# A change to a kernel

A Trainium2 kernel in raw Bass. Each change is traced through the code before it is run; then its result is given, and at the end why.

## The inputs

From the reference program:

~~~python
D_MODEL = 1024
BATCH = 1
SEQ = 512
DEPTH = 2
CTX_LEN = 256
GRID_W = 64
HEAD_DIM = 64
N_MIXERS = 4
GROUP_WIDTH = D_MODEL // N_MIXERS
GROUP_HEADS = GROUP_WIDTH // HEAD_DIM
Q_BLOCK = 128
MLA_NOPE = HEAD_DIM
MLA_ROPE = HEAD_DIM // 2
MLA_V = HEAD_DIM
MLA_KV_RANK = D_MODEL // 8
SWA_KV_HEADS = GROUP_HEADS // 2
SWA_WINDOW = 128
SWA_BLOCK = 128
NA_KH = 8
NA_KW = 16
NA_QB_W = 16
NA_KB_W = NA_QB_W + NA_KW
RET_CHUNK = 128
PEER_HEADS = 8
PEER_NKEYS = 128
PEER_EXPERTS = PEER_NKEYS * PEER_NKEYS
PEER_TOPK = 16
PEER_DKEY = 256
PEER_TOKEN_BLOCK = 128
ADA_CHUNKS = 6
ROPE_BASE = 10000.0
EPS = 1e-6
NEG_INF = -1e30
IN_SPLITS = (
    GROUP_HEADS * (MLA_NOPE + MLA_ROPE),
    MLA_KV_RANK,
    MLA_ROPE,
    GROUP_HEADS * HEAD_DIM,
    SWA_KV_HEADS * HEAD_DIM,
    SWA_KV_HEADS * HEAD_DIM,
    GROUP_WIDTH,
    GROUP_WIDTH,
    GROUP_WIDTH,
    GROUP_WIDTH,
    GROUP_WIDTH,
    GROUP_WIDTH,
    GROUP_WIDTH,
    GROUP_WIDTH,
)
def setup_inputs(seed: int = 0) -> dict:
    key = jax.random.key(seed)
    ks = jax.random.split(key, 26)
    f32 = jnp.float32
    L, D, H = DEPTH, D_MODEL, GROUP_HEADS
    nrm = lambda k, shape, s: jax.random.normal(k, shape, f32) * s
    gain = lambda k, shape: 1.0 + 0.02 * jax.random.normal(k, shape, f32)
    decay0 = jnp.asarray(np.log(2.0 ** (5 + np.arange(H)) - 1.0), f32)
    return {
        "x": nrm(ks[0], (BATCH, SEQ, D), 1.0),
        "c": nrm(ks[1], (BATCH, D), 1.0),
        "ctx": nrm(ks[2], (BATCH, CTX_LEN, D), 1.0),
        "c_ctx": nrm(ks[3], (D,), 1.0),
        "ada_w": nrm(ks[4], (L, D, ADA_CHUNKS * D), 0.5 * D ** -0.5),
        "ada_b": nrm(ks[5], (L, ADA_CHUNKS * D), 0.01),
        "norm_mix_g": gain(ks[6], (L, D)),
        "w_in": nrm(ks[7], (L, D, IN_WIDTH), D ** -0.5),
        "mla_kv_norm_g": gain(ks[8], (L, MLA_KV_RANK)),
        "mla_w_ukv": nrm(ks[9], (L, MLA_KV_RANK, H * (MLA_NOPE + MLA_V)), MLA_KV_RANK ** -0.5),
        "swa_sink": nrm(ks[10], (L, H), 0.5),
        "na_rpb": nrm(ks[11], (L, H, 2 * NA_KH - 1, 2 * NA_KW - 1), 0.1),
        "ret_decay_f": decay0 + nrm(ks[12], (L, H), 0.1),
        "ret_decay_b": decay0 + nrm(ks[13], (L, H), 0.1),
        "ret_gn_f": gain(ks[14], (L, GROUP_WIDTH)),
        "ret_gn_b": gain(ks[15], (L, GROUP_WIDTH)),
        "mix_beta": gain(ks[16], (L, D)),
        "w_out": nrm(ks[17], (L, D, D), D ** -0.5),
        "norm_ffn_g": gain(ks[18], (L, D)),
        "peer_wq": nrm(ks[19], (L, D, PEER_HEADS * PEER_DKEY), D ** -0.5),
        "peer_k1": nrm(ks[20], (L, PEER_NKEYS, PEER_DKEY // 2), (PEER_DKEY // 2) ** -0.5),
        "peer_k2": nrm(ks[21], (L, PEER_NKEYS, PEER_DKEY // 2), (PEER_DKEY // 2) ** -0.5),
        "peer_u": nrm(ks[22], (L, PEER_EXPERTS, D), D ** -0.5),
        "peer_v": nrm(ks[23], (L, PEER_EXPERTS, D), 0.5),
        "final_norm_g": gain(ks[24], (D,)),
    }
def setup_inputs(seed=0):
    import zlib
    import numpy as np
    out = dict(_drawn_inputs(seed))
    spreads = {}
    factors = {'ada_b': 2.798,
     'norm_mix_g': 4.054,
     'mla_kv_norm_g': 8.0,
     'swa_sink': 8.0,
     'na_rpb': 8.0,
     'ret_gn_f': 7.492,
     'ret_gn_b': 7.307,
     'mix_beta': 5.813,
     'norm_ffn_g': 24.704,
     'final_norm_g': 8.216}
    for name, (base, spread) in spreads.items():
        noise = np.random.default_rng([zlib.crc32(name.encode()), seed]).standard_normal(out[name].shape)
        drawn = base * np.exp(spread * noise) if base else spread * noise
        out[name] = jnp.asarray(drawn.astype(out[name].dtype))
    for name, factor in factors.items():
        out[name] = (out[name] * factor).astype(out[name].dtype)
    return out
~~~

## The kernel

This version passes the check below. Parts that the changes do not touch are left out, as marked.

~~~python
from contextlib import ExitStack
import numpy as np
import concourse.bass as bass
from concourse import mybir
F32 = mybir.dt.float32
U32 = mybir.dt.uint32
ALU = mybir.AluOpType
ACT = mybir.ActivationFunctionType
AX = mybir.AxisListType.X
P = 128
D = 1024
KD = D // P
LAYERS = 2
NCTX, NLAT = 256, 512
TILES = (NCTX + NLAT) // P
CT = NCTX // P
TOK = NCTX + NLAT
HEADS, HD = 4, 64
# ... lines 19 to 29 left out
ADA_CHUNKS = 6 * D // CH
MOD_FIRST = 4
MOD_BEFORE_FFN = ((7, 8), (9,), (), (), (), ())
MOD_EARLY = (2, 5, 7, 10)
MOD_BETWEEN = ((4, 5, 6), (7,), (8,), (9,), (10,), (11,))
PH, NKEYS, TOPK = 8, 128, 16
SLOTS = PH * TOPK
# ... lines 37 to 45 left out
BATCH = 2
# ... lines 47 to 49 left out
def na_mask():
    out = np.zeros((4, P, ROWS, 32), np.float32)
    p = np.arange(P)
    for j, cb in enumerate(col_starts()):
# ... lines 54 to 97 left out
        before = self.n
# ... lines 99 to 103 left out
def attention_items(kind, layer):
    items = []
    for t in range(CT if layer == LAYERS - 1 else 0, TILES):
# ... lines 107 to 118 left out
def first_layer_counts():
    c = {}
    for value, names in (
        (TILES, "c0 c0r c1 c1r c4 c4e c5 c5d c5e ckn ckr cks kd qe qt rke rkt sqe sqt u vme vmm "
                "ge gx gr gv oc inner osq pfb rg rm ro ry rye ryt topk stg xa xf"),
# ... lines 124 to 132 left out
        (16 * 2, "nt rtab gt gt2"),
# ... lines 134 to 149 left out
def att_base(kind, layer):
    per = [HEADS * TILES, HEADS * (TILES - CT)]
    return 3 * per[0] * layer + ("mla", "swa", "na").index(kind) * per[layer]
def nb_(which, layer):
    return 2 * TILES * layer + TILES * which
def width(spans):
    return sum(w for _, w in spans)
def build(nc, a, out):
    ctx = ExitStack()
    with ctx:
# ... lines 160 to 162 left out
        def S(name):
            if name not in sems:
                sems[name] = ctx.enter_context(nc.semaphore(name))
            return sems[name]
        xs = sb("xs", [P, TILES, D])
        hT = sb("hT", [P, KD, TOK])
        yT = sb("yT", [P, KD, TOK])
        wring = sb("wring", [P, WRING, GROUP_K, CH])
        ident = sb("ident", [P, P])
# ... lines 172 to 183 left out
        eps = sb("eps", [P, 1])
        ones = sb("ones", [P, 2])
        stat = sb("stat", [P, 4, 8])
# ... lines 187 to 189 left out
        ps = ctx.enter_context(nc.psum_tensor("ps", [P, 8, 512], F32))
# ... lines 191 to 211 left out
        rq = view(0, [2, TOK]); rk = view(6 * K, [2, TOK]); rkr = view(12 * K, [TILES, GW])
# ... lines 213 to 217 left out
        gates = view(42 * K, [2, D]); hrow = view(62 * K, [2, D]); junk = view(70 * K, [D])
# ... lines 219 to 223 left out
        uvr = view(0, [UVRING, 2 * D])
# ... lines 225 to 232 left out
        mod_late = tuple(hflat[:, i * D:(i + 1) * D].rearrange("p (a b) -> p a b", b=CH) for i in range(2))
        def mod_place(M, c):
            rows, bias = (mrow, adab) if M == 0 else mod_early if c < MOD_EARLY[-1] else mod_late
            return rows[:, c % 2, :], bias[:, c % 2, :]
        h2 = yT[:, :, :].rearrange("p a b -> p (a b)").rearrange("p (t d) -> p t d", d=D)
        norm_tables = ((h2[:, 0:4, :], h2[:, 4, :]), (view(0, [4, D]), view(16 * K, [D])))
        xt = hflat[:, 0:D]; gjunk = hflat[:, D:2 * D]; gtab = hflat[:, 2 * D:4 * D].rearrange("p (a b) -> p a b", b=D)
        dg = hflat[:, 4 * D:5 * D].rearrange("p (a b) -> p a b", b=P)
        small = hflat[:, 5 * D:6 * D]
# ... lines 242 to 249 left out
        def B(name, layer):
            return counts[name] if layer else 0
        scores_d = nc.dram_tensor("scores", (TILES, P, 2 * PH, NKEYS), F32, kind="Internal").ap()
        mods = nc.dram_tensor("mods", (LAYERS, 2, 6 * D), F32, kind="Internal").ap()
        block = ctx.enter_context(nc.Block())
        LAST = LAYERS - 1
        first_out = [0, CT]
        @block.sync
        def _(sp):
# ... lines 259 to 279 left out
            sp.dma_start(ident[:, :], a["c_ident"]).then_inc(S("in"), 16)
            sp.dma_start(xs[:, 0:CT, :], a["ctx"].rearrange("(t p) d -> p t d", p=P)).then_inc(S("in"), 16)
            sp.dma_start(xs[:, CT:TILES, :], a["x"].rearrange("(t p) d -> p t d", p=P)).then_inc(S("in"), 16)
# ... lines 283 to 289 left out
            for L in range(LAYERS):
                made = TILES - first_out[L]
                stream = [(a["w_in"][L], col, name, count, split) for col, name, count, split in (
                    (C_QCKV, "c0", TILES, True), (C_SWA, "c1", TILES, True), (C_NAQK, "c2", 4, False),
                    (C_NAV_RQ, "c3", 4, False), (C_RKV, "c4", TILES, True), (C_GATE, "c5", made, True))]
                after = {}
                if L < LAST:
# ... lines 297 to 300 left out
                for i, chunk in enumerate(stream):
# ... lines 302 to 304 left out
                if L < LAST:
# ... lines 306 to 313 left out
            for t in range(TILES - CT):
                sp.wait_ge(S("fin"), t + 1)
                sp.dma_start(out[t * P:(t + 1) * P, :], xs[:, CT + t, :]).then_inc(S("out"), 16)
            sp.wait_ge(S("out"), 16 * (TILES - CT))
        @block.tensor
        def _(pe):
# ... lines 320 to 328 left out
            def rows_chunk(L, tiles, ready, between=None, ctx_from=0, free=None):
                for half in range(2):
                    g = take(1)
                    for kk in range(GROUP_K):
                        k = half * GROUP_K + kk
                        for i, t in enumerate(tiles):
                            if k == 0 and free:
                                pe.wait_ge(free[0], free[1] + i + 1)
                            c0 = ctx_from if L == LAST and t < CT else 0
                            m = pe.matmul(ps[:, t, c0:CH], hT_or_y[0][:, k, t * P:(t + 1) * P],
                                          wring[:, g % WRING, kk, c0:CH], start=(k == 0), stop=(k == KD - 1))
                            if k == KD - 1 and t != tiles[-1]:
                                m.then_inc(ready, 1)
                    if half == 0:
                        m.then_inc(S("w_half"), 1)
                        if between:
                            between()
                m.then_inc(ready, 1)
            hT_or_y = [hT]
            for L in range(LAYERS):
# ... lines 349 to 362 left out
                if L:
                    pe.wait_ge(S("layer"), L)
# ... lines 365 to 368 left out
                def norm_transposes(tag, tiles, rows, between=None):
                    for i, t in enumerate(tiles):
# ... lines 371 to 375 left out
                        for k in range(KD):
                            m = pe.transpose(ps[:, 2 * (i % 2) + k // 4, (k % 4) * P:(k % 4 + 1) * P],
                                             rows(i, t)[:, k * P:(k + 1) * P], ident[:, :])
# ... lines 379 to 389 left out
                rows_chunk(L, range(TILES), S("c0"), ctx_from=384)
                pe.wait_ge(S("kre"), B("kre", L) + 1)
                for t in range(lo, TILES):
# ... lines 393 to 397 left out
                    for h in range(HEADS):
                        m = pe.transpose(ps[0:MLA_QK, 6 + t % 2, h * P:(h + 1) * P],
                                         prow[:, t % 3, h * MLA_QK:(h + 1) * MLA_QK], ident[:, :])
# ... lines 401 to 403 left out
                for t in range(TILES):
                    m = pe.transpose(ps[0:MLA_QK, 6 + t // 4, (t % 4) * P:(t % 4 + 1) * P], krrow[:, t, :], ident[:, :])
                m.then_inc(S("krt"), 1)
                pe.wait_ge(S("ckn"), B("ckn", L) + TILES)
                for t in range(TILES):
                    m = pe.transpose(ps[:, 4 + t // 4, (t % 4) * P:(t % 4 + 1) * P], ckv[:, t, :], ident[:, :])
# ... lines 410 to 427 left out
                rows_chunk(L, range(TILES), S("c1"), ctx_from=GW)
                for t in range(TILES):
# ... lines 430 to 434 left out
                    for b in range(2 if t >= lo else 0):
                        pe.transpose(ps[:, 6 + t % 2, b * P:(b + 1) * P],
                                     prow[:, t % 3, b * P:(b + 1) * P],
                                     ident[:, :])
                    pe.transpose(ps[:, 6 + t % 2, 2 * P:3 * P], prow[:, t % 3, GW:GW + P],
                                 ident[:, :]).then_inc(S("sqt"), 1)
                pe.wait_ge(S("sqe"), B("sqe", L) + TILES)
                def attention(kind):
# ... lines 443 to 470 left out
                    def turn(i):
# ... lines 472 to 475 left out
                        for b in range(w // P):
                            m = pe.transpose(ps[:, 4 + b // 4, (b % 4) * P:(b % 4 + 1) * P],
                                             pr[:, i % 2, b * P:(b + 1) * P], ident[:, :])
                        m.then_inc(S("a_t"), 1)
                    def values(i):
# ... lines 481 to 499 left out
                        for b, v in enumerate(rows):
# ... lines 501 to 503 left out
                    def turn_y(j):
                        pe.wait_ge(S("a_y"), ab + HEADS * (j + 1))
                        for b in range(2):
                            m = pe.transpose(ps[:, 7, b * P:(b + 1) * P], yr[:, j % 2, b * P:(b + 1) * P], ident[:, :])
# ... lines 508 to 530 left out
                for b in range(4):
                    if b % 2 == 0:
                        g = take(1)
                    for k in range(KD):
                        m = pe.matmul(ps[:, b, :], by_columns(g)[:, k, b % 2 * P:(b % 2 + 1) * P], hT[:, k, NCTX:TOK], start=(k == 0), stop=(k == KD - 1))
                    for k in range(KD if lo == 0 or b < 2 else 0):
                        m = pe.matmul(ps[:, 4 + b, 0:NCTX], by_columns(g)[:, k, b % 2 * P:(b % 2 + 1) * P],
                                      hT[:, k, 0:NCTX], start=(k == 0), stop=(k == KD - 1))
                    m.then_inc(S("c3"), 1)
                pe.wait_ge(S("c3e"), B("c3e", L) + 4)
                for v in range(9):
                    if v >= 2:
                        pe.wait_ge(S("vne"), B("vne", L) + v - 1)
                    first = v * P if v < CT else NCTX + HD * (v - CT)
                    for b in range(2):
                        m = pe.transpose(ps[:, 6 + v % 2, b * P:(b + 1) * P], pr[:, b, first:first + P], ident[:, :])
                    m.then_inc(S("vnt"), 1)
# ... lines 548 to 569 stand in the diff
                                          rv[:, t, b * P:(b + 1) * P], start=True, stop=True)
                    m.then_inc(S("u"), 1)
                if L < LAST:
                    modulation(L + 1, range(MOD_EARLY[0], MOD_EARLY[1]))
                    pe.wait_ge(S("mrow"), B("mrow", L + 1) + MOD_EARLY[1])
                pe.wait_ge(S("st"), B("st", L) + 1)
                pe.wait_ge(S("qd"), B("qd", L) + 4)
                def turn_out(j):
                    pe.wait_ge(S("ry"), B("ry", L) + j + 1)
                    if j >= 2:
                        pe.wait_ge(S("rye"), B("rye", L) + j - 1)
                    for b in range(2):
                        m = pe.transpose(ps[:, 6 + j % 2, b * P:(b + 1) * P], on[:, j % 3, b * P:(b + 1) * P], ident[:, :])
                    m.then_inc(S("ryt"), 1)
                for i in range(n + 1):
                    if i < n:
                        t = tiles[i]
# ... lines 587 to 616 left out
                rows_chunk(L, tiles, S("op"), last_outputs)
                if L < LAST:
                    modulation(L + 1, range(MOD_EARLY[1], MOD_EARLY[2]))
                rows_chunk(L, tiles, S("op"), free=(S("og"), B("og", L)))
                hT_or_y[0] = hT
                pe.wait_ge(S("og"), B("og", L) + 2 * len(tiles))
                norm_transposes(1, tiles, lambda i, t: h2[:, t, :],
                                None if L == LAST else lambda i: modulation(L + 1, MOD_BEFORE_FFN[i]))
# ... lines 625 to 652 left out
                                  qTb[:, j % 2, t * P:(t + 1) * P], keysT[:, j % 2, :], start=True, stop=True)
                m.then_inc(S("fs"), 1)
                if L < LAST:
                    pe.wait_ge(S("fse"), B("fse", L) + 2 * PH)
                    modulation(L + 1, range(MOD_EARLY[3], ADA_CHUNKS))
                pe.wait_ge(S("fse"), B("fse", L) + 2 * PH)
                with pe.Fori(0, len(tiles)) as i:
                    pe.wait_ge(S("stg"), B("stg", L) + i + 1)
                    for s in range(SLOTS):
                        pe.wait_ge(S("dg"), B("dg", L) + SLOTS * i + s + 1)
                        for h in range(2):
                            m = pe.matmul(ps[:, h, :], dg[:, s % 8, :], uvr[:, s % UVRING, D + 512 * h:D + 512 * h + 512],
                                          start=(s == 0), stop=(s == SLOTS - 1))
                        m.then_inc(S("em"), 1)
        @block.scalar
        def _(act):
# ... lines 669 to 674 stand in the diff
                tiles = list(range(lo, TILES))
                if L:
                    act.wait_ge(S("layer"), L)
                def load_bias(M, c):
                    act.dma_start(mod_place(M, c)[1][0:1, :], a["ada_b"][M:M + 1, c * CH:(c + 1) * CH]).then_inc(S(f"ab{c % 2}"), 16)
                def modulation(M, chunks, end):
                    for c in chunks:
                        act.wait_ge(S("mps"), B("mps", M) + c + 1)
                        if c + 2 < end:
                            load_bias(M, c + 2)
                        if c >= 2:
                            act.wait_ge(S(f"ms{c % 2}"), B(f"ms{c % 2}", M) + 16 * (c // 2))
                        nc.scalar.activation(mod_place(M, c)[0][0:2, :], ps[0:2, 6 + c % 2, :], ACT.Copy).then_inc(S("mrow"), 1)
                        act.wait_ge(S("mrow"), B("mrow", M) + c + 1)
                        act.dma_start(mods[M, :, c * CH:(c + 1) * CH], mod_place(M, c)[0][0:2, :]).then_inc(S(f"ms{c % 2}"), 16)
                def squares(tag, tiles):
                    act.wait_ge(S("eps"), 1)
                    for i, t in enumerate(tiles):
                        if tag:
                            act.wait_ge(S("xo"), B("xo", L) + len(tiles) + i + 1)
                        nc.scalar.activation(junk, xs[:, t, :], ACT.Square, accum_out=stat[:, 0, t:t + 1]).then_inc(S("n_sq"), 1)
                        act.wait_ge(S("n_sq"), nb_(tag, L) + i + 1)
                        nc.scalar.activation(stat[:, 1, t:t + 1], stat[:, 0, t:t + 1], ACT.Sqrt, scale=1.0 / D, bias=eps[:, 0:1]).then_inc(S("n_rt"), 1)
                def load_tables(M, tag, chunks):
# ... lines 699 to 701 left out
                    for s in range(2):
                        for w, c in ((0, 3 * tag + 1), (1, 3 * tag)):
                            act.dma_start(tabs[:, 2 * s + w, :], mods[M, s:s + 1, c * D:(c + 1) * D].partition_broadcast(P).rearrange("a b c -> a (b c)")).then_inc(S("n_tab"), 16)
                    g = a["norm_ffn_g"] if tag else a["norm_mix_g"]
                    act.dma_start(gain, g[M:M + 1, :].partition_broadcast(P).rearrange("a b c -> a (b c)")).then_inc(S("n_tab"), 16)
# ... lines 707 to 713 left out
                def norm(tag, tiles, between=None):
                    for i, t in enumerate(tiles):
# ... lines 716 to 749 left out
                nc.scalar.activation(stat[:, 1, 0:TILES], stat[:, 0, 0:TILES], ACT.Sqrt, scale=1.0 / P, bias=eps[:, 0:1]).then_inc(S("ckq"), 1)
# ... lines 751 to 756 left out
                def sq_out(t):
                    act.wait_ge(S("sqt"), B("sqt", L) + t + 1)
                    if t >= lo:
                        nc.scalar.activation(sq[:, :, t * P:(t + 1) * P], ps[:, 6 + t % 2, 0:2 * P].rearrange("p (b q) -> p b q", q=P), ACT.Copy, scale=0.125)
# ... lines 761 to 775 left out
                def attention(kind):
# ... lines 777 to 779 left out
                    def y_out(j):
# ... lines 781 to 783 left out
                        for b in range(2):
# ... lines 785 to 791 left out
                            m = nc.scalar.activation(dst, src, ACT.Copy, scale=beta[:, kb + b:kb + b + 1])
                        m.then_inc(S("a_ye"), 1)
                    for i in range(N + 3):
                        if i < N:
# ... lines 796 to 800 left out
                            if kind == "swa":
                                nc.scalar.activation(att[:, 3, c:c + 1], smallw[:, items[i][1]:items[i][1] + 1], ACT.Exp, bias=att[:, 1, c:c + 1])
                            nc.scalar.activation(pr[:, i % 2, 0:w], ps[:, 2 * (i % 2):2 * (i % 2) + 2, :].rearrange("p a b -> p (a b)")[:, 0:w],
                                                 ACT.Exp, scale=MLA_SCALE if kind == "mla" else 1.0,
                                                 bias=att[:, 1, c:c + 1], accum_out=att[:, 2, c:c + 1]).then_inc(S("a_exp"), 1)
# ... lines 806 to 811 left out
                for b in range(4):
                    act.wait_ge(S("c2"), B("c2", L) + b + 1)
                    dst, s = (nq, 0.125) if b < 2 else (nk, 1.0)
                    m = nc.scalar.activation(by_strip(dst[:, b % 2, NCTX:TOK]), ps[:, b, :].rearrange("p (r s c) -> p r s c", r=ROWS, c=8), ACT.Copy, scale=s)
                    if lo == 0 or b >= 2:
                        m = nc.scalar.activation(dst[:, b % 2, 0:NCTX], ps[:, 4 + b, 0:NCTX], ACT.Copy, scale=s)
# ... lines 818 to 832 left out
                for t in range(TILES):
                    act.wait_ge(S("c4"), B("c4", L) + t + 1)
                    nc.scalar.activation(rkr[:, t, :], ps[:, t, 0:GW], ACT.Copy, scale=0.125)
                    nc.scalar.activation(rv[:, t, :], ps[:, t, GW:2 * GW], ACT.Copy).then_inc(S("c4e"), 1)
                dec = smallw[:, 4:16]
                act.wait_ge(S("dabs"), B("dabs", L) + 1)
                nc.scalar.activation(rsm[:, 12:24], rsm[:, 0:12], ACT.Exp, scale=-1.0).then_inc(S("dex"), 1)
                act.wait_ge(S("dex"), B("dex", L) + 1)
                nc.scalar.activation(rsm[:, 24:36], rsm[:, 12:24], ACT.Ln, bias=1.0).then_inc(S("dln"), 1)
                act.wait_ge(S("lg"), B("lg", L) + 1)
                nc.scalar.activation(rsm[:, 56:64], rsm[:, 48:56], ACT.Exp).then_inc(S("kd8"), 1)
                nc.scalar.activation(rsm[:, 0:4], rsm[:, 44:48], ACT.Exp, scale=float(P)).then_inc(S("cd"), 1)
                act.wait_ge(S("rtab"), B("rtab", L) + 32)
                for d in range(2):
                    for h in range(HEADS):
                        c = 36 + 4 * d + h
                        nc.scalar.activation(dt_[:, d, h, :], rtab[:, d, :], ACT.Exp, scale=rsm[:, c:c + 1]).then_inc(S("dt"), 1)
                for b in range(2):
                    for d in range(2):
                        c = 44 + 2 * b + d
                        nc.scalar.activation(qdt[:, b, d, :], ptab[:, d * P:(d + 1) * P], ACT.Exp, scale=rsm[:, c:c + 1]).then_inc(S("qdt"), 1)
                for t in range(TILES):
                    act.wait_ge(S("rkt"), B("rkt", L) + t + 1)
                    nc.scalar.activation(rk[:, :, t * P:(t + 1) * P], ps[:, 6 + t % 2, 0:2 * P].rearrange("p (b q) -> p b q", q=P), ACT.Copy).then_inc(S("rke"), 1)
                if L < LAST:
                    load_bias(L + 1, 0)
                    load_bias(L + 1, 1)
                for i, t in enumerate(tiles):
                    act.wait_ge(S("c5"), B("c5", L) + i + 1)
                    nc.scalar.activation(gate[:, t, :], ps[:, t, :], ACT.Silu).then_inc(S("c5e"), 1)
                if L < LAST:
                    modulation(L + 1, range(0, MOD_EARLY[1]), MOD_EARLY[3])
                for j in range(len(tiles) + 4):
                    if j < len(tiles):
# ... lines 867 to 869 left out
                        nc.scalar.activation(osq, on[:, j % 3, :], ACT.Square).then_inc(S("osq"), 1)
                    if 1 <= j <= len(tiles):
                        act.wait_ge(S("gv"), B("gv", L) + j)
                        nc.scalar.activation(rsm[:, 20:28], rsm[:, 12:20], ACT.Sqrt, scale=1.0 / HD, bias=eps[:, 0:1]).then_inc(S("gr"), 1)
                    if j >= 4:
                        q, t = j - 4, tiles[j - 4]
                        act.wait_ge(S("ryt"), B("ryt", L) + q + 1)
                        for b in range(2):
                            m = nc.scalar.activation(yT[:, 6 + b, t * P:(t + 1) * P], ps[:, 6 + q % 2, b * P:(b + 1) * P], ACT.Copy, scale=beta[:, 6 + b:7 + b])
                        m.then_inc(S("rye"), 1)
                for s in range(2):
                    act.dma_start(gates[:, s, :], mods[L, s:s + 1, 2 * D:3 * D].partition_broadcast(P).rearrange("a b c -> a (b c)")).then_inc(S("gt"), 16)
                load_tables(L, 1, ADA_CHUNKS)
                if L < LAST:
                    modulation(L + 1, range(MOD_EARLY[1], MOD_EARLY[2]), MOD_EARLY[3])
                squares(1, tiles)
                norm(1, tiles, None if L == LAST else lambda i: modulation(L + 1, MOD_BEFORE_FFN[i], MOD_EARLY[3]))
                def store_scores(j):
                    act.wait_ge(S("fse"), B("fse", L) + j + 1)
                    act.dma_start(scores_d[lo:TILES, :, j, :].rearrange("t p n -> p t n"),
                                  stage[:, j % 2, lo * P:TOK].rearrange("p (t n) -> p t n", n=NKEYS)).then_inc(S(f"sd{j % 2}"), 16)
                for j in range(2 * PH):
                    if j >= 2:
                        store_scores(j - 2)
                    act.wait_ge(S("fq"), B("fq", L) + j + 1)
                    if j >= 2:
                        act.wait_ge(S("fs"), B("fs", L) + j - 1)
                    if lo == 0:
                        nc.scalar.activation(qTb[:, j % 2, 0:NCTX], ps[:, 2 * (j % 2) + 1, 0:256], ACT.Copy)
                    nc.scalar.activation(qTb[:, j % 2, NCTX:TOK], ps[:, 2 * (j % 2), :], ACT.Copy).then_inc(S("fqe"), 1)
# ... lines 900 to 906 stand in the diff
                    modulation(L + 1, range(MOD_EARLY[3], ADA_CHUNKS), ADA_CHUNKS)
                act.wait_ge(S("gx"), B("gx", L) + 1)
                nc.scalar.activation(gx[:, 1, :], gx[:, 0, :], ACT.Exp).then_inc(S("ge"), 1)
                def expert_gelus(i, ahead):
                    for q in range(SLOTS // BATCH):
                        act.wait_ge(S("dot"), B("dot", L) + (SLOTS // BATCH) * i + q + 1)
                        nc.scalar.activation(agel[:, q * BATCH:(q + 1) * BATCH], adot[:, q * BATCH:(q + 1) * BATCH], ACT.Gelu).then_inc(S("gel"), 1)
                        if ahead and q == GATES_AT:
                            act.wait_ge(S("gx"), B("gx", L) + i + 2)
                            nc.scalar.activation(gx[:, 1, :], gx[:, 0, :], ACT.Exp).then_inc(S("ge"), 1)
                with act.Fori(0, len(tiles) - 1) as i:
                    expert_gelus(i, True)
# ... lines 919 to 930 stand in the diff
            link.own = S("max_steps")
            v.memset(ones[:, :], 1.0)
            v.memset(eps[:, :], EPS).then_inc(S("eps"), 1)
            v.wait_ge(S("ce"), 1)
# ... lines 935 to 940 stand in the diff
                tiles = list(range(lo, TILES))
                def scale_tables(M, tag):
                    v.wait_ge(S("n_tab"), 16 * 5 * (2 * M + tag + 1))
                    tabs, gain = norm_tables[tag]
                    for s in range(2):
                        m = v.scalar_tensor_tensor(tabs[:, 2 * s, :], tabs[:, 2 * s, :], 1.0, gain, ALU.add, ALU.mult)
                    m.then_inc(S("n_scale"), 1)
                def norm(tag, tiles, rows, free):
                    v.wait_ge(S("n_scale"), 2 * L + tag + 1)
                    tabs, gain = norm_tables[tag]
                    for i, t in enumerate(tiles):
                        s = 0 if t < CT else 1
                        r = rows(i, t)
                        v.wait_ge(S("n_rt"), nb_(tag, L) + i + 1)
                        link(v.reciprocal(stat[:, 2, t:t + 1], stat[:, 1, t:t + 1]))
                        if free and i >= 2:
                            v.wait_ge(S("n_ht"), nb_(tag, L) + i - 1)
                        link(v.scalar_tensor_tensor(r, xs[:, t, :], stat[:, 2, t:t + 1], tabs[:, 2 * s, :], ALU.mult, ALU.mult))
# ... lines 959 to 963 left out
                def rope(x1, x2, cos, sin, tmp):
                    v.tensor_tensor(tmp[0], x1, cos, ALU.mult)
                    v.tensor_tensor(tmp[1], x2, sin, ALU.mult)
                    v.tensor_tensor(tmp[2], x1, sin, ALU.mult)
                    link(v.tensor_tensor(tmp[3], x2, cos, ALU.mult))
# ... lines 969 to 977 left out
                for t in range(TILES):
                    v.wait_ge(S("ckr"), B("ckr", L) + t + 1)
                    v.tensor_tensor_reduce(pT[:, 0, 0:P], ckv[:, t, :], ckv[:, t, :], 1.0, 0.0, ALU.mult, ALU.add, stat[:, 0, t:t + 1]).then_inc(S("cks"), 1)
                    v.wait_ge(S("cks"), B("cks", L) + t + 1)
                    if t >= CT:
                        v.wait_ge(S("c0r"), B("c0r", L) + t - lo + 1)
                        xq = prow[:, t % 3, 0:384].rearrange("p (h q) -> p h q", q=MLA_QK)[:, :, HD:MLA_QK].rearrange("p h (x r q) -> p h x r q", x=2, r=2)
                        bc = [rope16[:, t - CT, w, :, :].unsqueeze(1).to_broadcast([P, HEADS, 2, 8]) for w in range(2)]
                        tmp = pr[:, 0, 0:256].rearrange("p (i t x q) -> p i t x q", i=4, t=4, x=2)
                        rope(xq[:, :, :, 0, :], xq[:, :, :, 1, :], bc[0], bc[1], [tmp[:, i] for i in range(4)]).then_inc(S("rope"), 1)
# ... lines 988 to 990 left out
                link(v.reciprocal(stat[:, 2, 0:TILES], stat[:, 1, 0:TILES]))
                for t in range(TILES):
                    v.scalar_tensor_tensor(ckv[:, t, :], ckv[:, t, :], stat[:, 2, t:t + 1], gkv[:, :], ALU.mult, ALU.mult).then_inc(S("ckn"), 1)
# ... lines 994 to 996 left out
                for t in range(CT, TILES):
                    v.wait_ge(S("c1r"), B("c1r", L) + t + 1)
                    xq = prow[:, t % 3, 0:384].rearrange("p (h x r q) -> p h x r q", h=6, x=2, r=2)
                    bc = [rope32[:, t - CT, w, :, :].unsqueeze(1).to_broadcast([P, 6, 2, 16]) for w in range(2)]
                    tmp = pr[:, 0, 0:768].rearrange("p (i t x q) -> p i t x q", i=4, t=6, x=2)
                    rope(xq[:, :, :, 0, :], xq[:, :, :, 1, :], bc[0], bc[1], [tmp[:, i] for i in range(4)]).then_inc(S("rop2"), 1)
                    v.wait_ge(S("rop2"), B("rop2", L) + t - CT + 1)
                def attention(kind):
# ... lines 1005 to 1007 left out
                    for i in range(N + 2):
                        if i < N:
# ... lines 1010 to 1024 left out
                            if kind == "swa":
                                v.tensor_scalar(att[:, 1, c:c + 1], att[:, 0, c:c + 1], smallw[:, h:h + 1], -1.0, ALU.max, ALU.mult).then_inc(S("a_nm"), 1)
                            else:
                                v.tensor_scalar(att[:, 1, c:c + 1], att[:, 0, c:c + 1], -MLA_SCALE if kind == "mla" else -1.0, None, ALU.mult).then_inc(S("a_nm"), 1)
# ... lines 1029 to 1035 left out
                        if i >= 2:
# ... lines 1037 to 1044 left out
                            link(v.reciprocal(att[:, 5, c:c + 1], total))
# ... lines 1046 to 1048 left out
                            v.tensor_scalar(yr[:, g % 2, h * HD:(h + 1) * HD], ps[:, 6 + j % 2, 0:HD],
                                            att[:, 5, c:c + 1], None, ALU.mult).then_inc(S("a_y"), 1)
# ... lines 1051 to 1053 left out
                link(v.tensor_scalar(rsm[:, 12:24], smallw[:, 4:16], -1.0, None, ALU.mult))
# ... lines 1055 to 1058 left out
                v.tensor_tensor(rsm[:, 48:56], rsm[:, 36:44], ptab[:, 2 * P:2 * P + 8], ALU.mult).then_inc(S("lg"), 1)
                for i in range(8):
                    d, h = i // 4, i % 4
                    v.wait_ge(S("dt"), B("dt", L) + i + 1)
                    v.tensor_tensor(dt_[:, d, h, :], dt_[:, d, h, :], rtab[:, 2 + d, :], ALU.mult).then_inc(S("dtm"), 1)
                for i in range(4):
                    b, d = i // 2, i % 2
                    v.wait_ge(S("qdt"), B("qdt", L) + i + 1)
                    v.tensor_tensor(qd[:, b, d, lo * P:TOK].rearrange("p (t q) -> p t q", q=P), rq[:, b, lo * P:TOK].rearrange("p (t q) -> p t q", q=P),
                                    qdt[:, b, d, :].unsqueeze(1).to_broadcast([P, TILES - lo, P]), ALU.mult).then_inc(S("qd"), 1)
                v.wait_ge(S("kd8"), B("kd8", L) + 1)
                v.wait_ge(S("rtab"), B("rtab", L) + 32)
                for t in range(TILES):
                    v.wait_ge(S("c4e"), B("c4e", L) + t + 1)
                    for d in range(2):
                        m = v.tensor_tensor(kd[:, t, d, :].rearrange("p (h e) -> p h e", e=HD), rkr[:, t, :].rearrange("p (h e) -> p h e", e=HD),
                                            rsm[:, 56 + 4 * d:60 + 4 * d].unsqueeze(2).to_broadcast([P, HEADS, HD]), ALU.mult)
# ... lines 1076 to 1078 left out
                for step in range(TILES - 1):
                    for d, order in ((0, [0, 1, 2, 3, 4, 5]), (1, [1, 0, 5, 4, 3, 2])):
                        was, now = order[step], order[step + 1]
                        v.wait_ge(S("u"), B("u", L) + (TILES if d else was + 1))
                        for b in range(2):
                            c = 2 * b + d
                            for r0 in (0, HD):
                                last = v.scalar_tensor_tensor(st[r0:r0 + HD, now, c, r0:r0 + HD], st[r0:r0 + HD, was, c, r0:r0 + HD], rsm[r0:r0 + HD, c:c + 1],
                                                              ps[r0:r0 + HD, was, c * P + r0:c * P + r0 + HD], ALU.mult, ALU.add)
# ... lines 1088 to 1090 left out
                for j in range(n + 3):
                    if j < n:
# ... lines 1093 to 1095 left out
                        for d in range(2):
                            m = v.tensor_tensor(pfb[:, j % 2, d, :].rearrange("p (b w q) -> p b w q", b=2, w=2),
                                                ps[:, 2 * (j % 2):2 * (j % 2) + 2, 0:2 * P].rearrange("p w (b q) -> p b w q", b=2),
                                                dt_[:, d, :, :].rearrange("p (b w) q -> p b w q", w=2), ALU.mult)
                        m.then_inc(S("pfb"), 1)
                    if 1 <= j <= n:
# ... lines 1102 to 1109 left out
                        link(v.tensor_scalar(rsm[:, 4:12], rsm[:, 4:12], 1.0 / HD, None, ALU.mult))
                        v.tensor_tensor(on[:, q % 3, :].rearrange("p (g e) -> p g e", e=HD), po,
                                        rsm[:, 4:12].unsqueeze(2).to_broadcast([P, 8, HD]), ALU.subtract).then_inc(S("oc"), 1)
                    if j >= 3:
# ... lines 1114 to 1117 left out
                        link(v.reciprocal(rsm[:, 28:36], rsm[:, 20:28]))
                        o = on[:, q % 3, :].rearrange("p (g e) -> p g e", e=HD)
                        v.tensor_tensor(o, o, rsm[:, 28:36].unsqueeze(2).to_broadcast([P, 8, HD]), ALU.mult).then_inc(S("rm"), 1)
# ... lines 1121 to 1126 left out
                for c in range(2):
                    for i, t in enumerate(tiles):
# ... lines 1129 to 1131 left out
                        v.tensor_tensor(hrow[:, q % 2, 0:CH], ps[:, t, :], gates[:, s, c * CH:(c + 1) * CH], ALU.mult).then_inc(S("og"), 1)
                        v.wait_ge(S("og"), B("og", L) + q + 1)
                        v.tensor_tensor(xs[:, t, c * CH:(c + 1) * CH], xs[:, t, c * CH:(c + 1) * CH], hrow[:, q % 2, 0:CH], ALU.add).then_inc(S("xo"), 1)
# ... lines 1135 to 1150 left out
                def choose_pairs(top, idxn, h):
# ... lines 1152 to 1163 left out
                    for w in range(2):
                        link(v.tensor_tensor(oh, pabf[:, w, :].unsqueeze(2).to_broadcast([P, TOPK, TOPK]),
                                             iota[:, :].unsqueeze(1).to_broadcast([P, TOPK, TOPK]), ALU.is_equal))
                        link(v.tensor_tensor(oh, oh, i12f[:, w, :].unsqueeze(1).to_broadcast([P, TOPK, TOPK]), ALU.mult))
                        link(v.reduce_sum(sel[:, w, :], oh, AX))
                    link(v.tensor_scalar(sel[:, 0, :], sel[:, 0, :], float(NKEYS), float(L * EXPERTS), ALU.mult, ALU.add))
                    return v.tensor_tensor(idxn[:, h, :], sel[:, 0, :], sel[:, 1, :], ALU.add)
                def gates_ahead(n_):
# ... lines 1172 to 1175 left out
                    link(v.reciprocal(gs[:, 1, :], gs[:, 0, :]))
                    link(v.tensor_tensor(gx[:, 0, :].rearrange("p (h k) -> p h k", k=TOPK), g3, gs[:, 1, :].unsqueeze(2).to_broadcast([P, PH, TOPK]), ALU.mult))
# ... lines 1178 to 1180 left out
                for j in range(2 * PH):
                    v.wait_ge(S("fs"), B("fs", L) + j + 1)
                    if j == 2 * PH - 1:
                        if L < LAST:
# ... lines 1185 to 1201 left out
                if L < LAST:
                    for q in range(2):
                        v.wait_ge(S(f"ms{q}"), B(f"ms{q}", L + 1) + 16 * (ADA_CHUNKS // 2))
                NQ = SLOTS // BATCH
                def tile_body(i, s, ahead, last_one=False):
# ... lines 1207 to 1210 left out
                    def diagonals(q):
                        v.wait_ge(S("gel"), B("gel", L) + NQ * i + q + 1)
                        for s_ in range(q * BATCH, (q + 1) * BATCH):
                            if s_ >= 8:
                                v.wait_ge(S("em"), B("em", L) + SLOTS * i + s_ - 7)
                            v.tensor_scalar(dg[:, s_ % 8, :], ident[:, :], agel[:, s_:s_ + 1], gstage[:, s_:s_ + 1], ALU.mult, ALU.mult).then_inc(S("dg"), 1)
                    for q in range(NQ):
                        if ahead and q == CHOOSE_FROM:
                            v.wait_ge(S("sl"), B("sl", L) + 16 * i + 16)
                        for s_ in range(q * BATCH, (q + 1) * BATCH):
                            uses = slot_uses(s_ % UVRING)
                            v.wait_ge(S(f"uv{s_ % UVRING}"), B(f"uv{s_ % UVRING}", L) + 16 * uses * i + 16 * (s_ // UVRING + 1))
                            m = v.tensor_tensor_reduce(uvr[:, s_ % UVRING, 0:D], xt, uvr[:, s_ % UVRING, 0:D], 1.0, 0.0, ALU.mult, ALU.add, adot[:, s_:s_ + 1])
                        m.then_inc(S("dot"), 1)
                        if q:
                            diagonals(q - 1)
                        step = (q - CHOOSE_FROM) // CHOOSE_EVERY
                        h, part = step // 3, step % 3
                        if ahead and (q - CHOOSE_FROM) % CHOOSE_EVERY == 0 and 0 <= h < PH and part < 2:
                            choose_keys(lambda w: scn[:, 2 * h + w, :], (part,))
                        if ahead and (q - CHOOSE_FROM) % CHOOSE_EVERY == 0 and 0 <= h < PH and part == 2:
                            last = choose_pairs(top, idxn, h)
                            if h < PH - 1:
                                link.then_max(last)
# ... lines 1235 to 1242 stand in the diff
                        indices_out(idxn)
                    diagonals(NQ - 1)
                    v.wait_ge(S("em"), B("em", L) + SLOTS * i + SLOTS)
                    v.wait_ge(S("gt2"), B("gt2", L) + 32)
                    gj = gjunk.rearrange("p (a b) -> p a b", b=512)
                    v.tensor_tensor(gj, ps[:, 0:2, :], gtab[:, s, :].rearrange("p (a b) -> p a b", b=512), ALU.mult).then_inc(S("xa"), 1)
                    v.wait_ge(S("xa"), B("xa", L) + i + 1)
                    xrow = xs[:, bass.ds(t, 1), :].rearrange("p a b -> p (a b)")
                    v.tensor_tensor(xrow, xrow, gjunk, ALU.add).then_inc(S("xf"), 1)
                    v.wait_ge(S("xf"), B("xf", L) + i + 1)
                if lo == 0:
                    for i in link.loop(0, CT, CHOOSE_STEPS * PH + 2):
                        tile_body(i, 0, True)
                for i in link.loop(CT - lo, len(tiles) - 1, CHOOSE_STEPS * PH + 2):
# ... lines 1257 to 1267 stand in the diff
                n = f"_{L}"
                lo = first_out[L]
                if L:
                    g.wait_ge(S("layer"), L)
                sm = S("small")
                def bc(src, k=P):
                    return src.partition_broadcast(k).rearrange("a b c -> a (b c)")
                g.dma_start(wkr[:, :, :], a["w_in"][L].rearrange("(k p) n -> p k n", p=P)[:, :, C_KR:C_KR + 32]).then_inc(sm, 16)
                g.dma_start(wukv[:, :], a["mla_w_ukv"][L]).then_inc(sm, 16)
                g.dma_start(keysT[:, :, :], a["keys"][L].rearrange("w d n -> d w n")).then_inc(sm, 16)
                g.dma_start(gkv[:, :], bc(a["mla_kv_norm_g"][L:L + 1, :])).then_inc(sm, 16)
                g.dma_start(beta[:, :], a["mix_beta"][L]).then_inc(sm, 16)
                g.dma_start(smallw[:, 0:4], bc(a["swa_sink"][L:L + 1, :])).then_inc(sm, 16)
                g.dma_start(smallw[:, 4:12], bc(a["decay_rows"][L:L + 1, :])).then_inc(sm, 16)
                g.dma_start(smallw[:, 12:16], a["decay_cols"][L]).then_inc(sm, 16)
                g.wait_ge(S("kte"), B("kte", L) + 1)
# ... lines 1284 to 1301 left out
                g.dma_start(gn, bc(a["ret_gn"][L:L + 1, :])).then_inc(S("rtab"), 16)
                g.dma_start(rtab.rearrange("p a b -> p (a b)"), a["c_ret"]).then_inc(S("rtab"), 16)
                g.wait_ge(S("rtab"), B("rtab", L) + 32)
                for i in range(TILES - lo):
                    g.wait_ge(S("c5e"), B("c5e", L) + i + 1)
                    g.tensor_tensor(gate[:, i + lo, :], gate[:, i + lo, :], gn, ALU.mult).then_inc(S("c5d"), 1)
                g.wait_ge(S("c5d"), B("c5d", L) + TILES - lo)
                for i in range(TILES - lo):
                    o = on[:, i % 3, :]
                    g.wait_ge(S("rm"), B("rm", L) + i + 1)
                    g.tensor_tensor(o, o, gate[:, i + lo, :], ALU.mult).then_inc(S("rg"), 1)
                    g.wait_ge(S("rg"), B("rg", L) + i + 1)
                    g.tensor_tensor(o[:, 0:GW], o[:, 0:GW], o[:, GW:2 * GW], ALU.add).then_inc(S("ry"), 1)
                def gathers(i, first):
                    g.wait_ge(S("istg"), B("istg", L) + (1 if first else i + 2))
                    g.sem_inc(S("asked"), 1)
                    for s in range(SLOTS):
                        if first and s == (PH - 1) * TOPK:
                            g.wait_ge(S("istg"), B("istg", L) + 2)
                            g.sem_inc(S("asked"), 1)
                        if s >= UVRING or not first:
                            used = s - UVRING if s >= UVRING else s + UVRING * (slot_uses(s) - 1) - SLOTS
                            g.wait_ge(S("em"), B("em", L) + SLOTS * i + used + 1)
                            g.sem_inc(S("asked"), 1)
                        g.indirect_dma_start(uvr[:, s % UVRING, :], None, a["uv"],
                                             bass.IndirectOffsetOnAxis(ap=istage[:, s:s + 1], axis=0)).then_inc(S(f"uv{s % UVRING}"), 16)
# ... lines 1328 to 1335 stand in the diff
    L = LAYERS
    p = {}
    p["x"] = x["x"][0]
    p["ctx"] = x["ctx"][0]
    p["c"] = np.stack([x["c_ctx"], x["c"][0]]).reshape(2, KD, P).transpose(2, 1, 0)
    for name in ("ada_w", "ada_b", "norm_mix_g", "w_in", "mla_kv_norm_g", "mla_w_ukv", "swa_sink", "w_out", "norm_ffn_g", "peer_wq"):
        p[name] = x[name]
    q = np.arange(P)
    dr = np.arange(ROWS)[None, :] - (q // 8 % ROWS)[:, None] + ROWS - 1
    dc = np.clip(np.arange(NA_PITCH)[None, :] - 16 - (8 * (q // HD) + q % 8)[:, None] + 15, 0, 30)
    rpb = x["na_rpb"][:, :, dr[:, :, None], dc[:, None, :]]
    p["rpb"] = rpb.transpose(0, 2, 1, 3, 4).reshape(L, P, HEADS * ROWS * NA_PITCH)
    p["decay_rows"] = np.concatenate([x["ret_decay_f"], x["ret_decay_b"]], 1)
    both = np.stack([x["ret_decay_f"], x["ret_decay_b"]], 2).reshape(L, 2, 2, 2)
    p["decay_cols"] = np.repeat(both.transpose(0, 2, 1, 3), HD, axis=1).reshape(L, P, 4)
    p["ret_gn"] = np.concatenate([x["ret_gn_f"], x["ret_gn_b"]], 1)
    p["mix_beta"] = x["mix_beta"].reshape(L, KD, P).transpose(0, 2, 1)
    p["keys"] = np.stack([x["peer_k1"], x["peer_k2"]], 1).transpose(0, 1, 3, 2)
    p["uv"] = np.concatenate([x["peer_u"], x["peer_v"]], 2).reshape(L * EXPERTS, 2 * D)
    p["final_norm_g"] = x["final_norm_g"][None]
    p.update(constants())
    return {k: np.ascontiguousarray(v) for k, v in p.items()}
def program(nc, p):
    a = {k: nc.dram_tensor(f"in_{k}_dram", v.shape, mybir.dt.from_np(v.dtype), kind="ExternalInput").ap() for k, v in p.items()}
    out = nc.dram_tensor(_KERNEL_OUT, (NLAT, D), F32, kind="ExternalOutput").ap()
    build(nc, a, out)
def kernel(**inputs):
# ... lines 1363 to 1368 left out
    return r.results[0][_KERNEL_OUT].reshape(1, NLAT, D)
~~~

## The check

Each version is built for the chip and then run in the instruction-level simulator with its race detector on. The run must end, and the outputs must be finite and agree with the reference within bounds. A version can fail by a data race, a semaphore race, a deadlock, NaN or inf, wrong values, a read of memory that it has not written, or a refusal by the build. The simulator fills memory that was never written with NaN and refuses most reads of bytes that still belong to an earlier tile.

## Change 1, to the kernel above

~~~diff
--- before.py
+++ after.py
@@ -548,22 +548,24 @@
                 pe.wait_ge(S("vne"), B("vne", L) + 9)
                 attention("na")
                 rows_chunk(L, range(TILES), S("c4"))
-                pe.wait_ge(S("c4e"), B("c4e", L) + TILES)
-                for t in range(TILES):
-                    if t >= 2:
-                        pe.wait_ge(S("rke"), B("rke", L) + t - 1)
-                    for b in range(2):
-                        m = pe.transpose(ps[:, 6 + t % 2, b * P:(b + 1) * P], rkr[:, t, b * P:(b + 1) * P], ident[:, :])
-                    m.then_inc(S("rkt"), 1)
+                def turn_keys():
+                    pe.wait_ge(S("c4e"), B("c4e", L) + TILES)
+                    for t in range(TILES):
+                        if t >= 2:
+                            pe.wait_ge(S("rke"), B("rke", L) + t - 1)
+                        for b in range(2):
+                            m = pe.transpose(ps[:, 6 + t % 2, b * P:(b + 1) * P], rkr[:, t, b * P:(b + 1) * P], ident[:, :])
+                        m.then_inc(S("rkt"), 1)
                 tiles = list(range(lo, TILES))
                 n = len(tiles)
-                rows_chunk(L, tiles, S("c5"))
+                rows_chunk(L, tiles, S("c5"), turn_keys, free=(S("c4e"), B("c4e", L) + lo))
                 pe.wait_ge(S("rke"), B("rke", L) + TILES)
                 if L < LAST:
                     modulation(L + 1, range(0, MOD_EARLY[0]))
-                pe.wait_ge(S("c5e"), B("c5e", L) + n)
                 for t in range(TILES):
                     pe.wait_ge(S("kd"), B("kd", L) + t + 1)
+                    if t >= lo:
+                        pe.wait_ge(S("c5e"), B("c5e", L) + t - lo + 1)
                     for b in range(2):
                         for d in range(2):
                             m = pe.matmul(ps[:, t, (2 * b + d) * P:(2 * b + d + 1) * P], kd[:, t, d, b * P:(b + 1) * P],
@@ -669,6 +671,12 @@
             link = Chain(act, S("act"))
             act.wait_ge(S("c_in"), 16)
             nc.scalar.activation(cE[:, :, :], cT[:, :, :], ACT.Exp, scale=-1.0).then_inc(S("ce"), 1)
+            def last_squares(t):
+                i = t - CT
+                act.wait_ge(S("xf"), B("xf", LAST) + i + 1)
+                nc.scalar.activation(gjunk, xs[:, t, :], ACT.Square, accum_out=stat[:, 0, t:t + 1]).then_inc(S("fsq"), 1)
+                act.wait_ge(S("fsq"), i + 1)
+                nc.scalar.activation(stat[:, 1, t:t + 1], stat[:, 0, t:t + 1], ACT.Sqrt, scale=1.0 / D, bias=eps[:, 0:1]).then_inc(S("frt"), 1)
             for L in range(LAYERS):
                 n = f"_{L}"
                 lo = first_out[L]
@@ -900,7 +908,8 @@
                 store_scores(2 * PH - 2)
                 store_scores(2 * PH - 1)
                 for s in range(2):
-                    act.dma_start(gtab[:, s, :], mods[L, s:s + 1, 5 * D:6 * D].partition_broadcast(P).rearrange("a b c -> a (b c)")).then_inc(S("gt2"), 16)
+                    row = a["final_norm_g"] if L == LAST and s == 0 else mods[L, s:s + 1, 5 * D:6 * D]
+                    act.dma_start(gtab[:, s, :], row.partition_broadcast(P).rearrange("a b c -> a (b c)")).then_inc(S("gt2"), 16)
                 if L < LAST:
                     load_bias(L + 1, MOD_EARLY[3])
                     load_bias(L + 1, MOD_EARLY[3] + 1)
@@ -919,12 +928,11 @@
                 if L < LAST:
                     act.wait_ge(S("stg"), B("stg", L) + len(tiles))
                     load_tables(L + 1, 0, ADA_CHUNKS)
+                if L == LAST:
+                    for t in range(CT, TILES - 1):
+                        last_squares(t)
                 expert_gelus(len(tiles) - 1, False)
-            for i, t in enumerate(tiles):
-                act.wait_ge(S("layer"), LAYERS)
-                nc.scalar.activation(gjunk, xs[:, t, :], ACT.Square, accum_out=stat[:, 0, t:t + 1]).then_inc(S("fsq"), 1)
-                act.wait_ge(S("fsq"), i + 1)
-            nc.scalar.activation(stat[:, 1, CT:TILES], stat[:, 0, CT:TILES], ACT.Sqrt, scale=1.0 / D, bias=eps[:, 0:1]).then_inc(S("frt"), 1)
+            last_squares(TILES - 1)
         @block.vector
         def _(v):
             link = Chain(v, S("dve"))
@@ -935,6 +943,10 @@
             link(v.tensor_scalar(cE[:, :, :], cE[:, :, :], 1.0, None, ALU.add))
             link(v.reciprocal(cE[:, :, :], cE[:, :, :]))
             v.tensor_tensor(cT[:, :, :], cT[:, :, :], cE[:, :, :], ALU.mult).then_inc(S("silu"), 1)
+            def last_norm(t):
+                v.wait_ge(S("frt"), t - CT + 1)
+                link(v.reciprocal(stat[:, 2, t:t + 1], stat[:, 1, t:t + 1]))
+                v.scalar_tensor_tensor(xs[:, t, :], xs[:, t, :], stat[:, 2, t:t + 1], gtab[:, 0, :], ALU.mult, ALU.mult).then_inc(S("fin"), 1)
             for L in range(LAYERS):
                 n = f"_{L}"
                 lo = first_out[L]
@@ -1235,8 +1247,12 @@
                             else:
                                 last.then_inc(S("topk"), 1)
                                 v.wait_ge(S("topk"), B("topk", L) + i + 2)
-                        if L < LAST and last_one and q == NQ // 2:
+                        if last_one and L < LAST and q == NQ // 2:
                             scale_tables(L + 1, 0)
+                        if last_one and L == LAST and q == NQ // 2:
+                            v.wait_ge(S("gt2"), B("gt2", L) + 32)
+                            for t_ in range(CT, TILES - 1):
+                                last_norm(t_)
                         if ahead and q == GATES_AT + 1:
                             gates_ahead(i + 1)
                     if ahead:
@@ -1257,11 +1273,7 @@
                     tile_body(i, 1, True)
                 tile_body(len(tiles) - 1, 1, False, last_one=True)
                 v.sem_inc(S("layer"), 1)
-            v.wait_ge(S("frt"), 1)
-            v.wait_ge(S("fg"), 16)
-            link(v.reciprocal(stat[:, 2, CT:TILES], stat[:, 1, CT:TILES]))
-            for t in range(CT, TILES):
-                v.scalar_tensor_tensor(xs[:, t, :], xs[:, t, :], stat[:, 2, t:t + 1], gtab[:, 0, :], ALU.mult, ALU.mult).then_inc(S("fin"), 1)
+            last_norm(TILES - 1)
         @block.gpsimd
         def _(g):
             for L in range(LAYERS):
@@ -1328,8 +1340,6 @@
                 gathers(0, True)
                 with g.Fori(1, TILES - lo) as i:
                     gathers(i, False)
-            g.wait_ge(S("layer"), LAYERS)
-            g.dma_start(gtab[:, 0, :], bc(a["final_norm_g"])).then_inc(S("fg"), 16)
 _KERNEL_OUT = "out_0_dram"
 def laid_out(inputs):
     x = {k: np.asarray(v) for k, v in inputs.items()}
~~~

### Trace

1. The hunks, in order.
 - PE, first hunk: the `rkr` transposes move into `turn_keys`, which becomes the `between` of the `c5` chunk. That chunk gains `free=(S("c4e"), B("c4e", L) + lo)`. The single wait on `c5e` for all tiles becomes a per-tile wait before the `u` matmuls. Banks 0 to 7; semaphores `c4e`, `rkt`, `rke`, `c5e`, `kd`.
 - ACT, new `last_squares(t)`: waits `xf`, writes `gjunk` and `stat[:, 0, t]`, then `stat[:, 1, t]`; increments `fsq` and `frt`.
 - ACT gate loads: row 0 of `gtab` takes `final_norm_g` in the last layer.
 - ACT tail: `last_squares(2..4)` is called before the last tile's gelus, and `last_squares(5)` at the end.
 - DVE, new `last_norm(t)`: waits `frt`, writes `stat[:, 2, t]` and `xs[:, t, :]`, increments `fin`.
 - DVE tile body: `last_norm` for t = 2, 3, 4 at `q == NQ // 2` of the last tile.
 - DVE tail: the old final normalization with its waits on `frt` and `fg` is replaced by `last_norm(TILES - 1)`.
 - GpSimd: the `layer` wait and the `fg` DMA are gone.

2. Does the `c5` chunk overwrite `c4` results still being read? `c4` leaves tile t in bank t, and ACT copies both halves out, the second copy carrying `c4e`. In layer 0, lo = 0: the first matmul of tile i waits for `c4e` at 0 + i + 1, so tile 0 waits 1, tile 3 waits 4 and tile 5 waits 6. In layer 1, B = 6 and lo = 2: i = 0 is t = 2 and waits 6 + 2 + 1 = 9, the third copy, which is tile 2. The last is i = 3, t = 5, at 12. `pe.wait_ge(free[0], free[1] + i + 1)` matches the right tile each time.

3. Can `turn_keys` in the middle of the chunk hurt the open accumulations or hang? It writes banks 6 and 7, while the open groups are in banks 0 to 5. A first matmul clears written bits only in its own bank, by the Trainium skill's PSUM page, so the groups stay intact. For order, PE finishes half 0, waits `c4e` = B + 6, then transposes t = 0 and 1, and at t = 2 waits `rke` = B + 1. ACT does its `rke` loop before it waits on `c5`, so ACT never needs half 1 in order to serve `rkt`. No cycle appears. The half marker `w_half` is attached to the k = 3 matmul before `between()` runs, so the ring release does not depend on the transposes.

4. The `u` matmuls: bank t is reused after `c5e` for t >= lo, with value B + t - lo + 1. In layer 1, tiles 0 and 1 have no `c5` result. Their banks last held `c4`, and `v.wait_ge(S("c4e"), B("c4e", L) + t + 1)` precedes the `kd` product that PE waits for. ACT may still be reading bank t + 1 while PE writes bank t, but these are different banks. Modulation in banks 6 and 7 still follows `rke` = B + 6.

5. `gtab` row 0 in the last layer: tiles there run with s = 1 only, because `if lo == 0` is false for lo = 2, so row 0 is free for the final gain. Two DMAs still raise `gt2` by 32, and DVE waits `gt2` at B + 32 before `last_norm`. The input is (1, D), the same row shape as the `mods` slice. The replaced `fg` load has no remaining waiter. This closes.

6. Does `last_norm` deadlock? In the last tile, DVE at q = NQ // 2 waits `frt` = 1, 2, 3. ACT issues these before that tile's gelus, and they need only `xf` = 6 + 1, 6 + 2 and 6 + 3, which are raised by tiles 0 to 2. DVE reaches the middle of the last tile after raising all three. `diagonals(q - 1)` wants `gel`, which ACT gives after the squares. The squares do not need the last tile, so there is no cycle. The final call waits `xf` = 6 + 4 and gives `frt` = 4. `fin` rises in the order 2, 3, 4, 5, which matches the output DMAs.

7. Now `gjunk`. It is `hflat[:, D:2 * D]`. DVE writes it at every tile's end, `v.tensor_tensor(gj, ps[:, 0:2, :], ...)` raising `xa`, and reads it in `v.tensor_tensor(xrow, xrow, gjunk, ALU.add)` raising `xf`. The new ACT line writes the same bytes: `nc.scalar.activation(gjunk, xs[:, t, :], ACT.Square, ...)`. The question is whether each square is ordered against each of those DVE accesses.
 - Last tile, i = 3: the DVE write waits for `em`, which needs the diagonals, which need that tile's `gel`. ACT raises those after waiting for `fsq` = 3. This side is ordered.
 - Tile i = 2: the ACT loop `with act.Fori(0, len(tiles) - 1)` covers i = 0, 1, 2. After the last gelu of i = 2 the only thing before the squares in the last layer is the `L < LAST` block, which is skipped.

8. Following the values from there. ACT issues the last gelu of tile i = 2, and then `last_squares(2)`, where i = 0: `act.wait_ge(S("xf"), B("xf", LAST) + i + 1)` is `xf` >= 7. Tile 0 raised that long before, so the wait passes and the square writes `gjunk`. Next, `last_squares(3)` waits `xf` >= 8, also raised before tile 2 began, so it writes `gjunk` again. Only `last_squares(4)` waits `xf` >= 9, which tile i = 2 raises at its end.

9. Meanwhile DVE, after tile 2's last `gel`, runs `diagonals(NQ - 1)`, waits `em` for all 128 slots, writes `gjunk`, waits `xa`, then reads it. Could another wait order these two engines? ACT's last facts about DVE are the final `dot` of tile 2 and `xf` = 8; the `gx` wait at `GATES_AT` concerns an earlier q. DVE's last fact about ACT is the final `gel`, which precedes the square. DVE does not wait on `frt` until the next tile's middle. So neither side waits for the other: the squares of t = 2 and t = 3 and DVE's write and read of `gjunk` in tile 2 are unordered.

10. Is it also harmful in value? By the skill's overview, engines run in parallel and only semaphores order them. A square landing between the gated product and the add would put x squared into `xs` of tile 4. The timing is close: each square streams 1024 elements just after the gelu, while DVE needs two diagonals and PE's last matmuls first. The values may thus be right or wrong, but the accesses are unordered on every schedule.

11. Remaining places. `stat` columns are per tile and each stage is waited for by `fsq`, `frt` or `link`. The `xs` rows 2 and 3 that the squares read are final after their own `xf`, so those reads are sound. The last square waits `xf` = 10, after the last `gjunk` read.

12. Weighing. The PE rearrangement and the gain move hold. The shared scratch `gjunk` is the fault: the wait in `last_squares` protects the row of `xs` but not the scratch that tile 2 still uses. The forecast is a data race on `gjunk` between ACT's squares for t = 2 and t = 3 and DVE at the end of tile index 2 of the last layer, with wrong values only as a possible later effect.

Verdict before the run: it fails with a data race (chance of passing: 5 in 100).

### Result

The version failed with a data race.

~~~text
RaceCondition: Single-core race (core 0)
WRITE(hT) without proper synchronization with prior op WRITE(hT) which is Activation instruction #1324, but this WRITE is only synchronized with Activation instructions through #1321.
Prior Instruction I-8326 : ACT Activation wait:S[xf]>=8 out=[dt.float32@hT_set+1024:[[6144, 128], [1, 1024]], dt.float32@stat_set+3:[[32, 128], [1, 1]]] in=[dt.float32@xs_set+3072:[[6144, 128], [1, 1024]], 0, 1, 0] func=ActivationFunctionType.Square  update:S[fsq]++1
Current Instruction I-18307 : DVE TensorTensor wait:S[gt2]>=64 out=[dt.float32@hT_set+1024:[[6144, 128], [1, 1024]]] in=[dt.float32@ps_set:[[4096, 128], [1, 1024]], dt.float32@hT_set+3072:[[6144, 128], [1, 1024]]] op=AluOpType.mult  update:S[xa]++1
~~~

## Trying a fix

Steps 8 and 9 found it: I-8326 is the ACT square of t = 3 on `xf` >= 8, I-18307 the DVE product into `gjunk` at tile 2's end, with `gt2` >= 64. The early squares must wait for tile 2's `xf`, which follows its `gjunk` read.

~~~diff
--- before.py
+++ after.py
@@ -674,5 +674,5 @@
             def last_squares(t):
                 i = t - CT
-                act.wait_ge(S("xf"), B("xf", LAST) + i + 1)
+                act.wait_ge(S("xf"), B("xf", LAST) + max(i + 1, TILES - CT - 1))
                 nc.scalar.activation(gjunk, xs[:, t, :], ACT.Square, accum_out=stat[:, 0, t:t + 1]).then_inc(S("fsq"), 1)
                 act.wait_ge(S("fsq"), i + 1)
~~~

The squares of t = 2, 3 and 4 now wait for `xf` >= 9, raised after the third tile's product and add. The last tile's product follows its gelus, which follow these squares; the last square still waits for 10. No cycle arises: DVE raises 9 before it asks for `frt` or the last tile's `gel`. No count or space changes. The remaining risk is a second fault hidden in the PE or gain rearrangement, which traces clean. Chance of passing: 91 in 100.

The patched version passed the check.

The run confirms that the longer `xf` wait ends the race and that nothing behind it fails in the simulator; the patched version was not run on a chip. It cures the fault: each early square now follows the last earlier read of the scratch. It gives up only the overlap of the squares for t = 2 and 3 with the end of tile 2. No run tested the PE or gain hunks alone.

## Why change 1 failed

A wait orders only what precedes the increments it counts, as the printed lines show: counts raised by earlier tiles cover the rows of `xs`, not later uses of a shared scratch. Before the change `act.wait_ge(S("layer"), LAYERS)` protected it. A chip could be harmed: by the Trainium skill's overview, engines run in parallel and only semaphores order them, so squares could be added into `xs`, depending on timing.

The trace in hindsight. Steps 7 to 9 decided it, and they hold. The message names one of the two squares; the t = 2 square is equally unordered by the code. The pass of the patched version settles the doubts about `turn_keys`, the `free` wait and the `gtab` row for the checker only. Step 9 leaned on `GATES_AT`, whose value is left out, though DVE's `q == GATES_AT + 1` must also fall inside its loop, so that wait precedes the last gelu.

To carry over. When work is moved earlier and its wait is narrowed to the row it reads, check the scratch it writes as well: list every other user of that buffer and confirm that each is ordered either before the new write, by this wait or another, or after it, as the last tile's product is here by its `gel` and `em` waits.
